# A change to a kernel

A Trainium2 kernel in Tile. Each change is traced through the code before it is run; then its result is given, and at the end why.

## The inputs

From the reference program:

~~~python
D_MODEL = 1024
BATCH = 1
SEQ = 256
DEPTH = 2
CTX_LEN = 256
GRID_W = 64
HEAD_DIM = D_MODEL // 16
N_FOURIER_GROUPS = 4
N_NA_HEADS = 4
N_GLA_HEADS = 4
N_GQA_HEADS = 4
N_GQA_KV_HEADS = 2
GQA_GROUP = N_GQA_HEADS // N_GQA_KV_HEADS
GLA_DK = HEAD_DIM // 2
GLA_DV = HEAD_DIM
GLA_GATE_RANK = 16
GLA_TAU = 16.0
GLA_CHUNK = 64
NA_ROWS = 8
NA_COLS = 16
Q_BLOCK = 128
D_FF = 256 * ((8 * D_MODEL // 3 + 255) // 256)
ROPE_THETA = 10000.0
EPS = 1e-6
N_MOD = 9
W_FOURIER = N_FOURIER_GROUPS * HEAD_DIM
W_NA = N_NA_HEADS * HEAD_DIM
W_GLA = N_GLA_HEADS * GLA_DV
W_GQA = N_GQA_HEADS * HEAD_DIM
D_MIX = W_FOURIER + W_NA + W_GLA + W_GQA
D_IN = sum(w for _, w in IN_LAYOUT)
MEM_LEN = 256
ROPE_THETA_2 = 500000.0
MLA_HEADS = 8
MLA_NOPE = 64
MLA_ROPE = 32
MLA_V = 64
MLA_Q_LORA = 384
MLA_KV_LORA = 256
DIFF_HEADS = 8
DIFF_D = 64
DIFF_ROT = DIFF_D // 4
MEM_HEADS = 4
MEM_HD = 128
N_BRANCH = 3
D_FF_2 = 4 * D_MODEL
DEEPNORM_ALPHA = (2 * DEPTH) ** 0.25
LN_EPS = 1e-5
def setup_inputs(seed=0):
    out = dict(first_inputs(seed))
    for name, value in second_inputs(seed + 1).items():
        if name != "x":
            out[name + "_2"] = value
    return out
def setup_inputs(seed=0):
    import zlib
    import numpy as np
    out = dict(_drawn_inputs(seed))
    spreads = {}
    factors = {'na_q_norm': 8.0,
     'na_k_norm': 8.0,
     'na_rpb': 8.0,
     'gla_w_gate_f': 3.041,
     'gla_b_gate_f': 8.0,
     'gla_w_gate_b': 3.152,
     'gla_b_gate_b': 8.0,
     'gla_norm': 3.786,
     'gqa_q_norm': 8.0,
     'gqa_k_norm': 8.0,
     'b_gate_2': 8.0,
     'mla_q_norm_2': 8.0,
     'mla_kv_norm_2': 8.0,
     'diff_subln_2': 8.0}
    for name, (base, spread) in spreads.items():
        noise = np.random.default_rng([zlib.crc32(name.encode()), seed]).standard_normal(out[name].shape)
        drawn = base * np.exp(spread * noise) if base else spread * noise
        out[name] = jnp.asarray(drawn.astype(out[name].dtype))
    for name, factor in factors.items():
        out[name] = (out[name] * factor).astype(out[name].dtype)
    return out
~~~

## The kernel

This version passes the check below. Parts that the changes do not touch are left out, as marked.

~~~python
import math
from contextlib import ExitStack
from types import SimpleNamespace
import numpy as np
import concourse.bacc as bacc
import concourse.bass as bass
import concourse.tile as tile
from concourse import mybir
from concourse.bass_utils import run_bass_kernel_spmd
F32 = mybir.dt.float32
F32R = mybir.dt.float32r
I32 = mybir.dt.int32
U8 = mybir.dt.uint8
# ... lines 14 to 17 left out
P = 128
D = 1024
KD = D // P
S = 256
DEPTH = 2
# ... lines 23 to 27 left out
NFF2 = D_FF2 // P
EPS = 1e-6
LN_EPS = 1e-5
ALPHA = (2 * DEPTH) ** 0.25
# ... lines 32 to 38 stand in the diff
CST = {}
# ... lines 40 to 46 stand in the diff
NCST = _cst_layout()
FST = {"bcs": (0, 256), "cl": (256, 768), "sl": (768, 1280)}
VEC1 = ["na_q", "na_k", "gqa_q", "gqa_k", "gla_n", "bgf", "bgb"]
NV1 = len(VEC1)
# ... lines 51 to 53 left out
def build(nc, tc, A, out, tap=None, upto=99):
# ... lines 55 to 57 left out
def _build(ctx, nc, tc, A, out, tap, upto):
    act = nc.scalar.activation
    V = nc.vector
    mm = nc.tensor.matmul
    pool = lambda name, bufs=1, c=ctx, **k: c.enter_context(tc.tile_pool(name=name, bufs=bufs, **k))
    cp = pool("cp")
    wp = pool("wp", 1)
    pp = pool("pp", space=PSUM)
    BANKS = dict(mm=3, s=2, pt=1, po=1, pl=1)
    def PM(name, tag="mm"):
        return pp.tile([P, 512], F32, name=name, tag=tag, bufs=BANKS[tag])
# ... lines 69 to 71 left out
    C = {k: cst[:, a:b] for k, (a, b) in CST.items()}
# ... lines 73 to 75 left out
    xx = [x_all[:, d] for d in range(KD)]
    both = lambda t: t.unsqueeze(1).to_broadcast([P, 2, S])
    r2 = lambda t: t.rearrange("p (a b) -> p a b", b=256)
    WB, HB = 4, 4
    loaded = []
    def raw_panel(srcs, n, new=lambda: wp.tile([P, 1024], F32, name="w", tag="w", bufs=WB)):
        out = []
        for src in srcs:
            kc = src.shape[0] // P
            k0, step = 0, kc
            while k0 < kc:
                w = new()
                if k0 == 0:
                    step = -(-kc // -(-kc * n // w.shape[1]))
                k1 = min(kc, k0 + step)
                w = w[:, : (k1 - k0) * n].rearrange("p (k n) -> p k n", n=n)
                loaded.append(nc.sync.dma_start(out=w, in_=src[k0 * P:k1 * P].rearrange("(k p) n -> p k n", p=P)))
                out.append(w)
                k0 = k1
        return out
# ... lines 96 to 101 stand in the diff
        for w in raw_panel(srcs, n):
            kc = w.shape[1]
            h = wp.tile([P, 1024], F32R, name="wh", tag="wh", bufs=HB)[:, : kc * n].rearrange("p (k n) -> p k n", n=n)
            o = wp.tile([P, 1024], F32R, name="wl", tag="wl", bufs=HB)[:, : kc * n].rearrange("p (k n) -> p k n", n=n)
            split(w, h, o)
            for k in range(kc):
                hs.append(h[:, k])
                ls.append(o[:, k])
# ... lines 110 to 116 left out
    def lin_T(ps, pan, sel, H, c0, c1, step=512):
        ph, pl = pan
# ... lines 119 to 122 left out
    def lin_tok(ps, pan, sel, H, t0):
        ph, pl = pan
# ... lines 125 to 144 left out
    def log_sigmoid(ps, n, m, tp, biases=(0.0,)):
# ... lines 146 to 153 left out
        V.tensor_tensor(out=m, in0=m, in1=e, op=ALU.subtract)
    def rs_tiles(tp):
        return [tp.tile([P, 512], F32, name=n, tag="rs", bufs=2) for n in ("rsy", "rst")]
    def rstd(p, tiles, eps=EPS):
# ... lines 158 to 161 left out
        V.tensor_tensor(out=t, in0=y, in1=y, op=ALU.mult)
        V.scalar_tensor_tensor(out=t, in0=p, scalar=eps, in1=t, op0=ALU.add, op1=ALU.mult)
        V.scalar_tensor_tensor(out=t, in0=t, scalar=-3.0, in1=y, op0=ALU.add, op1=ALU.mult)
        return t
    flow = []
    def scores(parts, tp, bias=None):
# ... lines 168 to 180 left out
        V.tensor_reduce(out=nm, in_=s[:, :o].rearrange("p (m n) -> p m n", m=m), axis=AX.X, op=ALU.max, negate=True)
# ... lines 182 to 185 left out
        V.reciprocal(out=sm, in_=sm)
        return p, sm, n
    def transposed(p, nb, tp):
        pt = PM("pt", "pt")
# ... lines 190 to 194 left out
    def weights(parts, tp, bias=None):
# ... lines 196 to 206 left out
    def mem_values(l, M, t0, dst):
        for c in range(2):
# ... lines 209 to 212 left out
            act(out=r2(dst).rearrange("p (t c) n -> p t c n", c=2)[:, :, c], in_=r2(ps), func=AF.Copy)
    c1 = ExitStack()
    bp = c1.enter_context(tc.tile_pool(name="bp", bufs=1))
    z_all = cp.tile([P, KD, S], F32, name="z_all")
    zz = [z_all[:, d] for d in range(KD)]
    seqs = (x_all, z_all)
    fst = bp.tile([P, 1280], F32, name="fst")
    axial = bp.tile([P, 512], F32, name="axial")
    vec1 = bp.tile([P, DEPTH, NV1], F32, name="vec1")
    nc.gpsimd.dma_start(out=vec1, in_=A["vec1"])
# ... lines 223 to 229 stand in the diff
        for t, n in ((x_all, "xT"), (z_all, "ctxT")):
            nc.sync.dma_start(out=t[:, d:d + 4], in_=A[n][d * P:(d + 4) * P].rearrange("(k p) n -> p k n", p=P))
    sc = bp.tile([P, KD, 32], F32, name="sc")
    V.memset(sc, 0.0)
    other_table(act(out=sc[:, :, 2:4], in_=cc, func=AF.Tanh, scale=0.5))
    V.scalar_tensor_tensor(out=cc, in0=sc[:, :, 2:4], scalar=1.0, in1=cc, op0=ALU.add, op1=ALU.mult)
    V.memset(sc[:, :, 2:4], 0.0)
    act(out=sc[:, :, 0:2], in_=cc, func=AF.Copy, scale=0.5)
    gv = bp.tile([P, DEPTH, NV1], F32, name="gv")
    V.tensor_scalar(out=gv, in0=vec1, scalar1=-0.5, scalar2=None, op0=ALU.mult)
# ... lines 240 to 262 stand in the diff
        V.tensor_tensor(out=m, in0=m, in1=bmod[:, l, a:b].unsqueeze(2).to_broadcast([P, b - a, 2]), op=ALU.add)
        for i in range(9):
            u, v = max(a, 8 * i), min(b, 8 * i + 8)
            if u >= v:
                continue
            m = mods[l][:, u:v, :]
            if i in (1, 4, 7):
                V.tensor_scalar(out=m, in0=m, scalar1=1.0, scalar2=-0.5, op0=ALU.add, op1=ALU.mult)
            elif i in (2, 8):
                V.tensor_scalar(out=m, in0=m, scalar1=0.25, scalar2=None, op0=ALU.mult)
    def mvec(l, i, d, s):
# ... lines 274 to 290 stand in the diff
        if dp == 0:
            V.tensor_tensor(out=acc, in0=sq[:, :S], in1=sq[:, S:], op=ALU.add)
        elif dp < 3:
            for j in range(2):
                V.tensor_tensor(out=acc, in0=acc, in1=sq[:, j * S:j * S + S], op=ALU.add)
    def gathered(ps, acc, sq, dp):
        for i, src in enumerate([acc] if dp == 2 else [sq[:, :S], sq[:, S:]]):
            mm(ps[:, :S], C["oD"], src, start=dp == 2, stop=i == 1)
    class Norm:
        def __init__(self, l, ish, isc, ahead):
            self.args = l, ish, isc
            self.ahead = ahead
            self.ps, self.t, self.H = {}, None, ([], [])
        def add(self, dp, *ss):
            for s in ss:
                if self.t is None:
                    self.t = rs_tiles(mp)
                sq = tmp("sq")
                acc = self.t[1][:, s * S:s * S + S]
                act(out=r2(sq), in_=seqs[s][:, 2 * dp:2 * dp + 2], func=AF.Square)
                gather(acc, sq, dp)
                if dp >= 2:
                    if dp == 2:
                        self.ps[s] = PM("pn", ("pl", "pt")[s])
                    gathered(self.ps[s], acc, sq, dp)
# ... lines 316 to 320 left out
        def rstd(self, s):
            if s == 0:
                ln_exp_table()
            return rstd(self.ps[s][:, :S], [i[:, s * S:s * S + S] for i in self.t])
        def place(self):
            if not self.H[0]:
                self.h, self.l = ([mp.tile([P, 2, 512], F32R, name=n, tag=n, bufs=4) for _ in range(4)] for n in ("hh", "hl"))
                for i, ts in enumerate((self.h, self.l)):
                    self.H[i].extend(t[:, j] for t in ts for j in range(2))
        def apply(self, s, y, dps=range(4)):
            l, ish, isc = self.args
            self.place()
# ... lines 333 to 351 stand in the diff
                continue
            for j in range(2):
                y = PM("y")
                lin_T(y[:, :nseq * S], pn, cols(j * P, j * P + P), G, 0, nseq * S)
                for s in range(nseq):
                    residual(l, i, 2 * dp + j, y[:, s * S:s * S + S], s)
            if norm and dp:
                norm.add(dp - 1, *range(nseq))
        if not norm:
# ... lines 361 to 377 left out
    def ffn(l, n, H, first, igate, nseq, norm, side=None, step=256):
        w1, w3, w2 = (A[f"ffn{n}_w{i}"][l] for i in (1, 3, 2))
        n = nseq * S
        G = ([], [])
        def hidden(c0, c1, step=512):
            for c in range(c0, c1, 2):
                if c == 0:
                    p1, p3 = first
                else:
                    p1 = panel(w1[:, c * P:(c + 2) * P])
# ... lines 388 to 395 stand in the diff
                    us.append(u)
                for j in range(2):
                    u = us[j]
                    th = tmp("th")
                    other_table(act(out=th[:, :n], in_=u[:, :n], func=AF.Tanh, scale=0.5))
# ... lines 401 to 424 left out
        V.scalar_tensor_tensor(out=dst, in0=dst, scalar=gain, in1=y, op0=ALU.mult, op1=ALU.mult)
    def mixing(l, H, first, last, side=None):
# ... lines 427 to 435 left out
        T = SimpleNamespace()
# ... lines 437 to 442 left out
        def gla_in():
# ... lines 444 to 456 left out
            for k in range(KD):
                g = 32 * (k % 4)
                for i in range(2):
                    mm(ps[g:g + 32], wt[:, k], H[i][k].bitcast(F32), start=k < 4 and i == 0, stop=k >= 4 and i == 1,
                       tile_position=(0, g))
            gt = tmp("gt")
            act(out=gt, in_=ps, func=AF.Copy)
            BC = []
            for dr in range(2):
                pg = PM("pg", "pl")
                mm(pg, wg[:, l, dr, :], gt, start=True, stop=True)
                bias = vec1[:, l, 5 + dr:6 + dr]
                a, e = gslab("ga"), gslab("ge")
# ... lines 470 to 479 stand in the diff
            pan = wpan("gla_v")
            gvt = []
            for t in range(2):
# ... lines 483 to 485 left out
                o = gslab("gvt")
                act(out=o, in_=ps, func=AF.Copy)
                gvt.append(o)
            T.gla_v = lambda tb, a, b: gvt[tb // 2][:, (tb % 2) * 256 + a:(tb % 2) * 256 + b]
            T.gla = gq, gk, *BC
        def gla():
# ... lines 492 to 499 left out
            pt = PM("pkz", "pl")
# ... lines 501 to 506 left out
            for dr in range(2):
                for b in range(2):
                    mm(pst[:, dr * 256:(dr + 1) * 256], kt[:, (2 * dr + b) * P:(2 * dr + b + 1) * P], gla_v(2 + b, 0, 256),
                       start=b == 0, stop=b == 1)
            st = gslab("st")
            V.tensor_tensor(out=st.rearrange("p (a b) -> p a b", a=2), in0=pst.rearrange("p (a b) -> p a b", a=2),
                            in1=C["blk"].unsqueeze(1).to_broadcast([P, 2, 256]), op=ALU.mult)
            qx = gslab("qx")
            act(out=qx[:, :256], in_=bb[:, :256], func=AF.Exp, scale=TAU)
            act(out=qx[:, 256:], in_=cc_[:, :256], func=AF.Exp, scale=TAU)
            V.tensor_tensor(out=qx.rearrange("p (a b) -> p a b", a=2), in0=qx.rearrange("p (a b) -> p a b", a=2),
# ... lines 518 to 527 stand in the diff
                    qm = mp.tile([P, 2, 4, P], F32, name="qm", tag="qm", bufs=1)
                    for h in range(4):
                        dst = qm[:, :, h, :]
                        v = src.rearrange("p (b t) -> p b t", t=P)
                        if h % 2 == 0:
                            V.tensor_scalar(out=dst, in0=v, scalar1=C["hm"][:, h:h + 1], scalar2=None, op0=ALU.mult)
                        else:
                            act(out=dst, in_=v, func=AF.Copy, scale=C["hm"][:, h:h + 1])
                    return qm
                def level(B):
                    hf = B // 2
                    nb = 256 // B
                    d = mp.tile([P, 2, 256], F32, name="dl", tag="d2", bufs=2)
                    v4 = lambda t: t.rearrange("p (n t h) -> p n t h", t=2, h=hf)
                    b4, c4 = v4(bs), v4(cs)
                    dq, dk = v4(d[:, 0]), v4(d[:, 1])
                    bm = b4[:, :, 0, hf - 1:hf].to_broadcast([P, nb, hf])
                    cm = c4[:, :, 1, 0:1].to_broadcast([P, nb, hf])
                    V.tensor_tensor(out=dq[:, :, 1], in0=b4[:, :, 1], in1=bm, op=ALU.subtract)
                    V.tensor_tensor(out=dq[:, :, 0], in0=c4[:, :, 0], in1=cm, op=ALU.subtract)
                    V.tensor_tensor(out=dk[:, :, 0], in0=bm, in1=b4[:, :, 0], op=ALU.subtract)
                    V.tensor_tensor(out=dk[:, :, 1], in0=cm, in1=c4[:, :, 1], op=ALU.subtract)
                    act(out=d, in_=d, func=AF.Exp, scale=TAU)
# ... lines 551 to 579 stand in the diff
                        dst = po[:, qb * P:(qb + 1) * P]
                        if s == 0:
                            for dr in range(2):
                                mm(dst, st[:, dr * 256 + j * P:dr * 256 + j * P + P],
                                   qx[:, dr * 256 + qb * P:dr * 256 + (qb + 1) * P], start=dr == 0, stop=False)
                        for kb in range(2):
# ... lines 586 to 592 stand in the diff
                yield
        def na_in():
            pan = wpan("na_q")
# ... lines 596 to 621 left out
        def na():
            nq, nk, na_v = T.nq, T.nk, T.na_v
            new_out(slab, 2, 3)
            for hp in range(2):
                bts = []
                for j in range(2):
                    bt = mp.tile([P, 512], F32, name="rpb", tag="rpb", bufs=2)
# ... lines 629 to 631 left out
                for qb in range(2):
# ... lines 633 to 637 left out
                    po = PM("po", "po")[:, :P]
# ... lines 639 to 645 left out
            for qb in range(2 if zq else 0):
# ... lines 647 to 651 left out
                po = PM("po", "po")[:, :256]
# ... lines 653 to 661 left out
        def gqa_in():
            gqt = mp.tile([P, 3, 512], F32, name="gqt", tag="gqt", bufs=1)
# ... lines 664 to 677 left out
            pt = PM("pvt", "pt")
# ... lines 679 to 694 left out
        def gqa():
            gqt, qv = T.gqt, T.qv
            new_out(slab, 6, 7)
            for kv in range(2):
                r = slice(64 * kv, 64 * kv + 64)
                for z in range(2 if zq else 1):
                    for qb in range(2):
# ... lines 702 to 705 left out
                        else:
                            pt = weights([(gqt[r, c, w], gqt[r, 2, 256:]) for c in range(2)], mp)
                            at = lambda c, b: pt[:, (2 * c + b) * P:(2 * c + b + 1) * P]
                        po = PM("po", "po")[:, :P]
# ... lines 710 to 765 left out
        todo = {f.__name__: f() for f in (gla_in, gla, na_in, na, gqa_in, gqa, gate, fourier, gla_out)}
# ... lines 767 to 774 left out
    def _block2(c2):
        xp = c2.enter_context(tc.tile_pool(name="x2", bufs=1))
        mp = c2.enter_context(tc.tile_pool(name="b2", bufs=1))
        big = lambda name, dt=F32: mp.tile([P, 8, 256], dt, name=name, tag="big", bufs=7)
        med = lambda name, dt=F32: mp.tile([P, 1024], dt, name=name, tag="med", bufs=8)
        tmp = lambda name="t": mp.tile([P, 512], F32, name=name, tag="tmp", bufs=3)
        x2 = lambda dp: x_all[:, 2 * dp:2 * dp + 2]
# ... lines 782 to 797 stand in the diff
            a = VEC2[name][0] + k
            return (v2 if scaled else vec2)[:, l, a:a + 1]
        for l in range(DEPTH):
# ... lines 801 to 803 left out
        def tables2():
            nlam = mp.tile([P, DEPTH], F32, name="nlam")
# ... lines 806 to 857 left out
        def rms2(raws, mat, l, name, hi, lo):
            n = len(raws)
            pq = PM("prm", "pl")
            for k, r in enumerate(raws):
                sq = tmp("sq2")[:, :256]
                act(out=sq, in_=r, func=AF.Square)
                mm(pq[:, :256], C[mat], sq, start=k == 0, stop=k == n - 1)
            y = rstd(pq[:, :256], rs_tiles(mp))
            for k, r in enumerate(raws):
                t = tmp("rm2")[:, :256]
# ... lines 868 to 875 stand in the diff
                    ps = PM("pls", "pt")
                    for d in range(2):
# ... lines 878 to 884 stand in the diff
                    src = src.rearrange("p a b -> p (a b)")
                    acc = self.t[0][:, i * S:i * S + S]
                    gather(acc, src, dp)
                    if dp >= 2:
                        gathered(ps, acc, src, dp)
            def finish(self, l, g, b, final):
                t = tmp("lnt")
                m, v = t[:, :S], t[:, S:]
# ... lines 893 to 907 stand in the diff
            pan = lambda o, n=256: panel(W[:, o:o + n])
            def lin2(pn, name, tag="mm"):
                ps = PM(name, tag)
                for j in range(2):
                    lin_T(ps[:, j * 256:j * 256 + 256], pn, cols(j * P, j * P + P), X, 0, 256)
# ... lines 913 to 927 left out
            for c in range(2):
                act(out=mq[:, c * 512:c * 512 + 512], in_=lin2(pan(OFF2["mq"] + 256 * c), "pmq"), func=AF.Copy,
                    scale=P ** -0.5)
# ... lines 931 to 967 left out
            for hp in range(4):
                for qb in range(2):
                    w = slice(qb * P, qb * P + P)
                    pt = weights([(q[:96, h, w], K[:96, h]) for h in (2 * hp, 2 * hp + 1)], mp)
                    po = PM("po", "po")[:, :P]
# ... lines 973 to 980 left out
            for hp in range(2):
                for qb in range(2):
                    w = slice(qb * P, qb * P + P)
                    pt = weights([(mq[:, 256 * h + qb * P:256 * h + (qb + 1) * P], mk[l][:, 256 * h:256 * h + 256])
                                  for h in (2 * hp, 2 * hp + 1)], mp)
                    po = PM("pmo", "po")[:, :256]
# ... lines 987 to 1009 left out
            for hp in range(4):
                for qb in range(2):
# ... lines 1012 to 1020 left out
                    pt = transposed(p0, 4, mp)
                    po = PM("pdo", "po")[:, :256]
# ... lines 1023 to 1054 left out
            for dp in range(4):
                cs = slice(dp * 256, dp * 256 + 256)
                pd = panel(wb[512:1536, cs])
                ph, pl = panel(wb[0:512, cs], wb[1536:2048, cs])
# ... lines 1059 to 1061 left out
                for j in range(2):
                    d = 2 * dp + j
                    ps = PM("pbm")
                    lin_T(ps[:, :256], (ph[0:4], pl[0:4]), cols(j * P, j * P + P), OM, 0, 256)
                    lin_T(ps[:, 256:], (ph[4:8], pl[4:8]), cols(j * P, j * P + P), OE, 0, 256)
                    m, m2 = tmp("m")[:, :256], tmp("m2")[:, :256]
                    V.tensor_tensor(out=m, in0=G[1][:, d], in1=pd_ps[:, 256 * j:256 * j + 256], op=ALU.mult)
                    for br, o in ((0, 0), (2, 256)):
                        V.tensor_tensor(out=m2, in0=G[br][:, d], in1=ps[:, o:o + 256], op=ALU.mult)
                        V.tensor_tensor(out=m, in0=m, in1=m2, op=ALU.add)
# ... lines 1072 to 1085 stand in the diff
            X = norm.finish(l, "g1", "b1", False)
            for d in range(KD):
                tap("ln1_%d_%d" % (l, d), xx[d])
            hid = {}
            def hidden(g, c0, c1):
# ... lines 1091 to 1093 left out
                for c in range(c0, c1):
                    o = g * 1024 + c * 256
                    ps = lin2(panel(A["mlp_w1_2"][l][:, o:o + 256]), "pm1")
                    t = tmp("rl")
                    act(out=t, in_=ps, func=AF.Relu)
                    V.tensor_tensor(out=t, in0=t, in1=ps, op=ALU.mult)
                    split(r2(t), gh[:, 2 * c:2 * c + 2], gl[:, 2 * c:2 * c + 2])
# ... lines 1101 to 1107 stand in the diff
                if g < 3:
                    hidden(g + 1, 0, 1)
                gh, gl = hid[g]
                GG = ([gh[:, k] for k in range(8)], [gl[:, k] for k in range(8)])
                for dp in range(4):
                    pn = panel(A["mlp_w2_2"][l][g * 1024:g * 1024 + 1024, dp * 256:dp * 256 + 256])
# ... lines 1114 to 1121 left out
            X = norm.finish(l, "g2", "b2", l == DEPTH - 1)
            if l == 0:
                mv.append(med("mv"))
                mem_values(1, M, 0, mv[1])
            for d in range(KD):
                tap("ln2_%d_%d" % (l, d), xx[d])
            if upto == 20 + l:
                return
    def stepper(l, j0, j1, first=None):
# ... lines 1131 to 1142 stand in the diff
    norm = Norm(0, 0, 1, ffn_ahead(0, 1))
    for dp in range(4):
        norm.add(dp, 0, 1)
    ys = [norm.rstd(s) for s in range(2)]
    norm.first = []
    for dp in range(4):
        mod_panels(0, (dp, 4 + dp), **(dict(new=lambda: gslab("wm")) if dp else {}))
        for s in range(2):
            norm.apply(s, ys[s], [dp])
        if dp < 2:
            norm.first.append(panel(norm.ahead[dp]))
    for l in range(DEPTH):
        last = l == DEPTH - 1
        nseq = 1 if last else 2
        side = None if l else stepper(0, 8, 36, lambda: mixing_constants(loaded[-1]))
        now, norm = norm, Norm(l, 3, 4, [A["w_in"][l][:, OFF["gla_qk"]:OFF["gla_qk"] + 256]])
# ... lines 1159 to 1164 left out
        side = None if l else stepper(1, 0, 36)
        MX = mixing(l, norm.H, norm.first, last, side)
        norm = Norm(l, 6, 7, [A["mem_w_kv_2"][0][:, i * 256:i * 256 + 256] for i in range(2)] if last else ffn_ahead(l, 2))
# ... lines 1168 to 1177 left out
        now, norm = norm, None if last else Norm(l + 1, 0, 1, ffn_ahead(l + 1, 1))
# ... lines 1179 to 1194 left out
def _consts():
# ... lines 1196 to 1232 left out
    fr = np.float32(10000.0) ** (-np.arange(16, dtype=np.float32) / np.float32(16))
    ang = np.concatenate([row[:, None] * fr, col[:, None] * fr], -1).astype(np.float32).T.astype(np.float64)
    ax = np.zeros((P, 512))
    for h in range(2):
        ax[64 * h:64 * h + 32, :256] = np.cos(ang)
# ... lines 1238 to 1247 stand in the diff
    cs = np.clip(c - 8, 0, 48)
    inside = (c[None] >= cs[:, None]) & (c[None] < cs[:, None] + 16)
    ri = r[None] - r[:, None] + 7
    ci = np.clip(c[None] - c[:, None] + 15, 0, 30)
    b = np.where(inside, rpb[:, :, ri, ci], np.float32(-1e30))
    return np.ascontiguousarray(b.reshape(DEPTH, 4, 2, P, 256).transpose(0, 1, 3, 2, 4))
def arrays(i):
    f = lambda n: np.asarray(i[n])
    a = {n: f(n) for n in ("w_mod", "ffn1_w1", "ffn1_w3", "ffn1_w2", "w_in", "w_out", "ffn2_w1", "ffn2_w3", "ffn2_w2")}
# ... lines 1257 to 1280 left out
def kernel(**inputs):
    nc = bacc.Bacc("TRN2", target_bir_lowering=False, num_devices=1)
    a = arrays(inputs)
    A = {k: nc.dram_tensor("in_" + k, v.shape, mybir.dt.from_np(v.dtype), kind="ExternalInput").ap() for k, v in a.items()}
# ... lines 1285 to 1289 left out
~~~

## The check

Each version is built for the chip and then run in the instruction-level simulator with its race detector on. The run must end, and the outputs must be finite and agree with the reference within bounds. A version can fail by a data race, a semaphore race, a deadlock, NaN or inf, wrong values, a read of memory that it has not written, or a refusal by the build. The simulator fills memory that was never written with NaN and refuses most reads of bytes that still belong to an earlier tile. Tile gives a tile its slot at its first write; tiles of one tag take their slots in the order in which the code first writes them, while other ready work may be reordered; a deadlock over slots is found when the kernel is built. The race detector takes semaphore waits and drains, with what follows from them, as order. Queue order serves between TensorE's matmuls and transposes, except in the row-tile case below; on another engine it does not order a compute instruction's write after an earlier compute instruction's read, whatever the distance. It also counts as data races, when nothing orders them, two engines on one PSUM bank and 32-partition quadrant, reads included; two matmuls from different row tiles of one tiling mode into one bank and quadrant; and two Pool instructions in which different Q7 cores both read or both write the same 16 partitions, the cores being counted from each operand's start partition. A wait on an engine's compute instruction covers its earlier compute instructions. Most reads of SBUF or PSUM bytes last written under another tensor's name are refused, padding included.

## Change 1, to the kernel above

~~~diff
--- before.py
+++ after.py
@@ -32,7 +32,7 @@
 OFF = dict(fourier=0, na_q=256, na_k=512, na_v=768, gla_qk=1024, gla_v=1280, gla_r=1536,
            gates=1792, gqa_q=1824, gqa_kv=2080)
 OFF2 = dict(c=0, dq=672, dk=1696, dv=2720, mq=3744, gates=4256)
-LEVELS = [64, 32, 16, 8, 4, 2]
+LEVELS = [16, 8, 4, 2]
 NMASK = len(LEVELS) + 1
 ORDER = [("gla_in", 9), ("na_in", 9), ("na", 99), ("gla", 99), ("gqa_in", 9), ("gqa", 99), ("fourier", 9), ("gate", 9),
          ("gla_out", 9)]
@@ -40,7 +40,7 @@
 def _cst_layout():
     o = 0
     for name, w in (("ident", 128), ("oD", 128), ("eps", 2), ("hm", 4), ("inv", 4), ("b64", 128), ("o384", 128),
-                    ("o256", 128), ("o128", 128), ("blk", 256), ("one", 256)):
+                    ("o256", 128), ("o128", 128), ("blk", 256), ("one", 1)):
         CST[name] = (o, o + w)
         o += w
     return o
@@ -96,6 +96,9 @@
     def split(src, hi, lo):
         act(out=hi, in_=src, func=AF.Copy)
         V.tensor_tensor(out=lo, in0=src, in1=hi.bitcast(F32), op=ALU.subtract)
+    def biased_split(src, b, hi, lo):
+        act(out=hi, in_=src, func=AF.Identity, bias=b)
+        V.scalar_tensor_tensor(out=lo, in0=src, scalar=b, in1=hi.bitcast(F32), op0=ALU.add, op1=ALU.subtract)
     def panel(*srcs):
         n = srcs[0].shape[1]
         hs, ls = [], []
@@ -223,7 +226,7 @@
     bmod = bp.tile([P, DEPTH, 72], F32, name="bmod")
     nc.gpsimd.dma_start(out=bmod, in_=A["b_mod"])
     wg = bp.tile([P, DEPTH, 2, P], F32, name="wg")
-    masks = bp.tile([P, NMASK, P], U8, name="masks")
+    masks = bp.tile([P, NMASK, 32], U8, name="masks")
     cc = bp.tile([P, KD, 2], F32, name="cc")
     nc.sync.dma_start(out=cc, in_=A["cc"])
     for d in range(0, KD, 4):
@@ -240,23 +243,23 @@
     V.tensor_scalar(out=gv[:, :, 0:1], in0=gv[:, :, 0:1], scalar1=0.125, scalar2=None, op0=ALU.mult)
     V.tensor_scalar(out=gv[:, :, 2:3], in0=gv[:, :, 2:3], scalar1=0.125, scalar2=None, op0=ALU.mult)
     mods = [bp.tile([P, 72, 2], F32, name=f"mod{l}") for l in range(DEPTH)]
-    def mod_panels(l, js, **kw):
+    def mod_panels(l, js, n=1, **kw):
         for j in js:
-            w = raw_panel([A["w_mod"][l][:, j * 256:(j + 1) * 256]], 256, **kw)
+            w = raw_panel([A["w_mod"][l][:, j * 256:(j + n) * 256]], 256 * n, **kw)
             ps = PM("pmod", "s")
             for k, wk in enumerate(t[:, i] for t in w for i in range(t.shape[1])):
                 g = 32 * (k % 4)
-                mm(ps[g:g + 32, :256], sc[:, k, :], wk, start=k < 4, stop=k >= 4, tile_position=(0, g))
-            rows = bp.tile([P, 256], F32, name="mrow", tag="mrow", bufs=1)
-            act(out=rows, in_=ps[:, :256], func=AF.Copy)
+                mm(ps[g:g + 32, : 256 * n], sc[:, k, :], wk, start=k < 4, stop=k >= 4, tile_position=(0, g))
+            rows = mp.tile([P, 512], F32, name="mrow", tag="rpb", bufs=2)
+            act(out=rows[:, : 256 * n], in_=ps[:, : 256 * n], func=AF.Copy)
             pt = PM("pmt", "pt")
-            for b in range(2):
+            for b in range(2 * n):
                 nc.tensor.transpose(pt[:, b * P:(b + 1) * P], rows[:, b * P:(b + 1) * P], C["ident"])
             V.tensor_reduce(
-                out=mods[l][:, 2 * j:2 * j + 2, :],
-                in_=pt[:, :256].rearrange("p (b g s) -> p b s g", b=2, g=4)[:, :, 0:2, :],
+                out=mods[l][:, 2 * j:2 * (j + n), :],
+                in_=pt[:, : 256 * n].rearrange("p (b g s) -> p b s g", b=2 * n, g=4)[:, :, 0:2, :],
                 axis=AX.X, op=ALU.add)
-            mod_finish(l, j, j + 1)
+            mod_finish(l, j, j + n)
     def mod_finish(l, j0, j1):
         a, b = 2 * j0, 2 * j1
         m = mods[l][:, a:b, :]
@@ -274,17 +277,16 @@
         return mods[l][:, 8 * i + d, s:s + 1]
     mp = c1.enter_context(tc.tile_pool(name="mp", bufs=1))
     slab = lambda name, dt=F32: mp.tile([P, 512], dt, name=name, tag="slab", bufs=10)
-    gslab = lambda name, dt=F32: mp.tile([P, 512], dt, name=name, tag="gslab", bufs=12)
+    gslab = lambda name, dt=F32: mp.tile([P, 512], dt, name=name, tag="gslab", bufs=10)
     tmp = lambda name="t": mp.tile([P, 512], F32, name=name, tag="tmp", bufs=3)
     def mixing_constants(after):
         loads = []
         for t, n in ((cst[:, first:], A["cst"][:, first:]), (vec2, A["vec2"]), (wg, A["wg"]), (fst, A["fst"]),
                      (axial, A["axial"])):
             loads.append(nc.sync.dma_start(out=t, in_=n))
-        for m0, m1 in ((0, 4), (4, NMASK)):
-            mi = mp.tile([P, 512], I32, name="mi", tag="tmp", bufs=3).rearrange("p (m t) -> p m t", t=P)[:, : m1 - m0]
-            loads.append(nc.sync.dma_start(out=mi, in_=A["masks"][:, m0:m1]))
-            V.tensor_copy(out=masks[:, m0:m1], in_=mi)
+        mi = mp.tile([P, 512], I32, name="mi", tag="tmp", bufs=3)[:, : NMASK * 32].rearrange("p (m t) -> p m t", t=32)
+        loads.append(nc.sync.dma_start(out=mi, in_=A["masks"]))
+        V.tensor_copy(out=masks, in_=mi)
         for i in loads:
             behind(i, after)
     def gather(acc, sq, dp):
@@ -333,19 +335,19 @@
             o = slice(s * S, s * S + S)
             for dp in dps:
                 t = tmp("ht")
-                V.tensor_tensor(out=r2(t), in0=seqs[s][:, 2 * dp:2 * dp + 2], in1=both(y), op=ALU.mult)
                 for j in range(2):
                     d, w = 2 * dp + j, t[:, j * S:j * S + S]
-                    act(out=w, in_=w, func=AF.Identity, scale=mvec(l, isc, d, s), bias=mvec(l, ish, d, s))
-                split(r2(t), self.h[dp][:, :, o], self.l[dp][:, :, o])
+                    V.scalar_tensor_tensor(out=w, in0=seqs[s][:, d], scalar=mvec(l, isc, d, s), in1=y, op0=ALU.mult,
+                                           op1=ALU.mult)
+                    biased_split(w, mvec(l, ish, d, s), self.h[dp][:, j, o], self.l[dp][:, j, o])
     def residual(l, i, d, ps, s):
         V.scalar_tensor_tensor(out=seqs[s][:, d], in0=ps, scalar=mvec(l, i, d, s), in1=seqs[s][:, d], op0=ALU.mult,
                                op1=ALU.add)
     def project(l, i, src, G, nseq, norm=None, side=None):
         held = []
         for dp in range(4):
-            if side:
-                side()
+            if side and dp % 2 == 0:
+                side(2)
             pn = panel(src(dp))
             if norm and nseq == 2 and dp >= 2:
                 held.append(pn)
@@ -388,8 +390,7 @@
                     p3 = panel(w3[:, c * P:(c + 2) * P])
                 us = []
                 if side:
-                    side()
-                    side()
+                    side(2)
                 for j in range(2):
                     u = PM("u")
                     lin_T(u[:, :n], p1, cols(j * P, j * P + P), H, 0, n, step)
@@ -470,10 +471,10 @@
                 log_sigmoid(pg, 512, e, mp, (bias,))
                 for o in (0, 256):
                     if dr == 0:
-                        V.tensor_tensor_scan(out=a[:, o:o + 256], data0=C["one"], data1=e[:, o:o + 256], initial=0.0,
+                        V.tensor_tensor_scan(out=a[:, o:o + 256], data0=C["one"].to_broadcast([P, 256]), data1=e[:, o:o + 256], initial=0.0,
                                              op0=ALU.mult, op1=ALU.add)
                     else:
-                        V.tensor_tensor_scan(out=a[:, o:o + 256][:, ::-1], data0=C["one"], data1=e[:, o:o + 256][:, ::-1],
+                        V.tensor_tensor_scan(out=a[:, o:o + 256][:, ::-1], data0=C["one"].to_broadcast([P, 256]), data1=e[:, o:o + 256][:, ::-1],
                                              initial=0.0, op0=ALU.mult, op1=ALU.add)
                 BC.append(a)
             yield
@@ -518,10 +519,7 @@
                             in1=gq[:, :256].unsqueeze(1).to_broadcast([P, 2, 256]), op=ALU.mult)
             go = T.go = []
             yield
-            bch = lambda m: m.unsqueeze(1).to_broadcast([P, 4, P])
-            h4 = lambda t: t.rearrange("p (h t) -> p h t", h=4)
             for s in range(nT // 256):
-                ST = {}
                 o = 256 * s
                 bs, cs, qs, ks = (t[:, o:o + 256] for t in (bb, cc_, gq, gk))
                 def masked_q(src):
@@ -551,29 +549,44 @@
                     V.tensor_tensor(out=d[:, 0], in0=d[:, 0], in1=qs, op=ALU.mult)
                     V.tensor_tensor(out=d[:, 1], in0=d[:, 1], in1=ks, op=ALU.mult)
                     return masked_q(d[:, 0]), d[:, 1]
-                def products(qm, ke, other):
+                def products(qm, ke, n, other):
+                    ps = PM("pl", "pl")
                     for kb in range(2):
-                        qb = kb ^ 1 if other else kb
-                        ps = PM("pl", "pl")
-                        mm(ps, ke[:, kb * P:(kb + 1) * P], qm[:, qb].rearrange("p h t -> p (h t)"), start=True, stop=True)
-                        yield kb, qb, ps
-                for B, other in ((256, True), (128, False)):
-                    qm, ke = level(B)
-                    for kb, qb, ps in products(qm, ke, other):
-                        t = gslab("ST")
-                        act(out=t, in_=ps, func=AF.Copy)
-                        ST[kb, qb] = t
+                        for c in range(0, P, n):
+                            o = c ^ n if other else c
+                            mm(ps[c:c + n, 4 * n * kb:4 * n * kb + 4 * n], ke[:, kb * P + c:kb * P + c + n],
+                               qm[:, kb, :, o:o + n], start=True, stop=True)
+                    return ps[:, : 8 * n].rearrange("p (b h t) -> p b h t", b=2, h=4)
+                qm, ke = level(256)
+                ST = []
+                for kb in range(2):
+                    ps = PM("pl", "pl")
+                    mm(ps, ke[:, kb * P:(kb + 1) * P], qm[:, kb ^ 1].rearrange("p h t -> p (h t)"), start=True, stop=True)
+                    t = gslab("ST")
+                    act(out=t, in_=ps, func=AF.Copy)
+                    ST.append(t.rearrange("p (h t) -> p h t", h=4))
+                yield
+                SD = mp.tile([P, 2, 4, P], F32, name="SD", tag="SD", bufs=1)
+                for n in (64, 32):
+                    ps = products(*level(2 * n), n, True)
+                    for c in range(0, P, n):
+                        act(out=SD[c:c + n, :, :, (c ^ n):(c ^ n) + n], in_=ps[c:c + n], func=AF.Copy)
                     yield
+                SQ = mp.tile([P, 256], F32, name="SQ", tag="SQ", bufs=1)
+                SQ = SQ.rearrange("p (b h t) -> p b h t", b=2, h=4)
+                act(out=SQ, in_=products(*level(32), 32, False), func=AF.Copy)
+                yield
+                def put_masked(i, ps):
+                    m = masks[:, i:i + 1, :].unsqueeze(1).to_broadcast([P, 2, 4, 32])
+                    V.copy_predicated(out=SQ, mask=m, data=ps)
                 for i, B in enumerate(LEVELS):
-                    qm, ke = level(B)
-                    for kb, qb, ps in products(qm, ke, False):
-                        V.copy_predicated(out=h4(ST[kb, qb]), mask=bch(masks[:, i, :]), data=h4(ps))
+                    put_masked(i, products(*level(B), 32, False))
                     yield
                 q2 = mp.tile([P, 2, 256], F32, name="q2", tag="d2", bufs=2)[:, 0]
                 V.tensor_scalar(out=q2, in0=qs, scalar1=2.0, scalar2=None, op0=ALU.mult)
-                qm = masked_q(q2)
-                for kb, qb, ps in products(qm, ks, False):
-                    V.copy_predicated(out=h4(ST[kb, qb]), mask=bch(masks[:, NMASK - 1, :]), data=h4(ps))
+                put_masked(NMASK - 1, products(masked_q(q2), ks, 32, False))
+                for c in range(0, P, 32):
+                    act(out=SD[c:c + 32, :, :, c:c + 32], in_=SQ[c:c + 32], func=AF.Copy)
                 for j in range(2):
                     po = PM("pgo", "pl")
                     for qb in range(2):
@@ -586,7 +599,7 @@
                             for e in range(2):
                                 h = 2 * j + e
                                 mm(dst[64 * e:64 * e + 64], gla_v(2 * s + kb, 64 * h, 64 * h + 64),
-                                   ST[kb, qb][:, h * P:(h + 1) * P], start=s == 1 and kb == 0, stop=kb == 1)
+                                   SD[:, kb, h, :] if kb == qb else ST[kb][:, h, :], start=s == 1 and kb == 0, stop=kb == 1)
                     if s == 0:
                         go.append(mp.tile([P, 512], F32, name="go", tag="go", bufs=2))
                     act(out=go[j][:, o:o + 256], in_=po[:, :256], func=AF.Copy)
@@ -782,16 +795,19 @@
         class Parts:
             def __init__(self):
                 self.h, self.l = [], []
-            def add(self, dp):
-                h, o = (xp.tile([P, 2, S], F32R, name=n, tag=n, bufs=4) for n in ("xh", "xl"))
-                split(x2(dp), h, o)
-                self.h += [h[:, 0], h[:, 1]]
-                self.l += [o[:, 0], o[:, 1]]
+            def add(self, d, b=None):
+                h, o = (xp.tile([P, S], F32R, name=n, tag=n, bufs=8) for n in ("xh", "xl"))
+                if b is None:
+                    split(xx[d], h, o)
+                else:
+                    biased_split(xx[d], b, h, o)
+                self.h.append(h)
+                self.l.append(o)
             def __getitem__(self, i):
                 return (self.h, self.l)[i]
         X = Parts()
-        for dp in range(4):
-            X.add(dp)
+        for d in range(KD):
+            X.add(d)
         v2 = mp.tile([P, DEPTH, NV2], F32, name="v2s")
         V.tensor_scalar(out=v2, in0=vec2, scalar1=-0.5, scalar2=None, op0=ALU.mult)
         def vec(l, name, k, scaled=True):
@@ -868,8 +884,8 @@
                 V.scalar_tensor_tensor(out=t, in0=r, scalar=vec(l, name, k), in1=y, op0=ALU.mult, op1=ALU.mult)
                 split(t, hi[:, k], lo[:, k])
         class LayerNorm:
-            def __init__(self):
-                self.d, self.v = PM("pld", "pl"), PM("plv", "po")
+            def __init__(self, factor):
+                self.d, self.v, self.factor = PM("pld", "pl"), PM("plv", "po"), factor
                 self.t = rs_tiles(mp)
             def add(self, dp):
                 if dp == 0:
@@ -878,7 +894,9 @@
                         mm(ps[:, :S], C["o256"], xx[d], start=d == 0, stop=d == 1)
                     self.s = tmp("shift")[:, :S]
                     act(out=self.s, in_=ps[:, :S], func=AF.Copy)
-                V.tensor_tensor(out=x2(dp), in0=x2(dp), in1=both(self.s), op=ALU.subtract)
+                for i in {0: (0, 2, 3), 1: (1,)}.get(dp, ()):
+                    f = self.factor if i >= 2 else 1.0
+                    V.scalar_tensor_tensor(out=x2(i), in0=x2(i), scalar=f, in1=both(self.s), op0=ALU.mult, op1=ALU.subtract)
                 sq = r2(tmp("sql"))
                 act(out=sq, in_=x2(dp), func=AF.Square)
                 for i, (ps, src) in enumerate(((self.d, x2(dp)), (self.v, sq))):
@@ -893,15 +911,17 @@
                 act(out=m, in_=self.d[:, :S], func=AF.Square)
                 V.tensor_tensor(out=v, in0=self.v[:, :S], in1=m, op=ALU.subtract)
                 y = rstd(v, self.t, eps=LN_EPS)
-                V.tensor_tensor(out=m, in0=self.d[:, :S], in1=y, op=ALU.mult)
                 X = None if final else Parts()
                 for dp in range(4):
-                    V.tensor_tensor(out=x2(dp), in0=x2(dp), in1=both(y), op=ALU.mult)
-                    V.tensor_tensor(out=x2(dp), in0=x2(dp), in1=both(m), op=ALU.subtract)
-                    for d in (2 * dp, 2 * dp + 1):
-                        act(out=xx[d], in_=xx[d], func=AF.Identity, scale=vec(l, g, d), bias=vec(l, b, d, False))
-                    if not final:
-                        X.add(dp)
+                    V.tensor_tensor(out=x2(dp), in0=x2(dp), in1=both(self.d[:, :S]), op=ALU.subtract)
+                for dp in range(4):
+                    for j in range(2):
+                        d = 2 * dp + j
+                        V.scalar_tensor_tensor(out=xx[d], in0=xx[d], scalar=vec(l, g, d), in1=y, op0=ALU.mult, op1=ALU.mult)
+                        if not final:
+                            X.add(d, vec(l, b, d, False))
+                for d in range(KD):
+                    act(out=xx[d], in_=xx[d], func=AF.Identity, bias=vec(l, b, d, False))
                 return X
         for l in range(DEPTH):
             W = A["w_in_2"][l]
@@ -1072,14 +1092,15 @@
                     split(m, gmh[:, d], gml[:, d])
             if l == 0:
                 M = memory()
-            norm = LayerNorm()
+            norm = LayerNorm(ALPHA)
             MG = ([gmh[:, k] for k in range(8)], [gml[:, k] for k in range(8)])
             for dp in range(4):
                 pn = panel(A["w_out_2"][l][:, dp * 256:dp * 256 + 256])
                 ps = PM("pwo")
                 for j in range(2):
                     lin_T(ps[:, 256 * j:256 * j + 256], pn, cols(j * P, j * P + P), MG, 0, 256)
-                V.scalar_tensor_tensor(out=x2(dp), in0=x2(dp), scalar=ALPHA, in1=r2(ps), op0=ALU.mult, op1=ALU.add)
+                V.scalar_tensor_tensor(out=x2(dp), in0=x2(dp), scalar=ALPHA if dp < 2 else 1.0, in1=r2(ps), op0=ALU.mult,
+                                       op1=ALU.add)
                 if dp:
                     norm.add(dp - 1)
             norm.add(3)
@@ -1101,7 +1122,7 @@
             if l == 0:
                 mk.append(med("mk"))
                 mem_keys((panel(A["mem_w_kv_2"][1][:, i * 256:i * 256 + 256]) for i in range(2)), M, 0, mk[1])
-            norm = LayerNorm()
+            norm = LayerNorm(1.0)
             hidden(0, 0, 1)
             for g in range(4):
                 hidden(g, 1, 4)
@@ -1131,12 +1152,21 @@
         todo = list(range(j0, j1))
         if first:
             todo.insert(4, None)
-        def side():
+        places = []
+        def place():
+            places.append(None)
+            tag = ('qm', 'SD', 'gqt', 'w')[(len(places) - 1) % 4]
+            if tag == "w":
+                return wp.tile([P, 1024], F32, name="w", tag="w", bufs=WB)
+            return mp.tile([P, 1536 if tag == "gqt" else 1024], F32, name="wm", tag=tag, bufs=1)[:, :1024]
+        def side(n=1):
             if todo and todo[0] is None:
                 todo.pop(0)
                 first()
             elif todo:
-                mod_panels(l, [todo.pop(0)])
+                n = min(n, todo.index(None) if None in todo else len(todo))
+                mod_panels(l, [todo[0]], n, **(dict(new=place) if n > 1 else {}))
+                del todo[:n]
         return side
     def ffn_ahead(l, n):
         return [A[f"ffn{n}_w{i}"][l][:, :2 * P] for i in (1, 3)]
@@ -1238,10 +1268,11 @@
         ax[64 * h + 32:64 * h + 64, :256] = np.cos(ang)
         ax[64 * h:64 * h + 32, 256:] = -np.sin(ang)
         ax[64 * h + 32:64 * h + 64, 256:] = np.sin(ang)
-    m = np.zeros((P, NMASK, P), np.int32)
+    m = np.zeros((P, NMASK, 32), np.int32)
+    p, q = p[:, None] % 32, np.arange(32)[None]
     for i, B in enumerate(LEVELS):
-        m[:, i] = (p[:, None] // B == p[None] // B)
-    m[:, NMASK - 1] = np.eye(P)
+        m[:, i] = p // B == q // B
+    m[:, NMASK - 1] = p == q
     return c, f.astype(np.float32), ax.astype(np.float32), m
 def _rpb_layout(rpb):
     r, c = np.arange(256) // 64, np.arange(256) % 64
~~~

### Trace

1. Hunks in order.
- `LEVELS` drops 64 and 32, so `NMASK` goes from 7 to 5. Constant `one` is 1 wide.
- `biased_split` is new (ScalarE Identity with bias, then a VectorE scalar_tensor_tensor).
- `masks` becomes `[P, 5, 32]` U8.
- `mod_panels` takes `n` panels. Its `rows` move from `bp` to `mp` tag `rpb` (2 slots). Bank tags are `s` and `pt`.
- `gslab` has 10 slots instead of 12. The mask load becomes one `tmp` tile.
- `Norm.apply` is fused. `project` and `ffn` call `side(2)`.
- The scans use a broadcast `one`.
- `gla`: `products` now writes column tiles in one `pl` bank. New tiles are `SD` and `SQ`; `ST` is a list of two.
- `Parts` has 8+8 tiles `[P, S]`. `LayerNorm` takes a factor and a new order; `finish` is rewritten.
- `stepper` gains `place`, over tags `qm`, `SD`, `gqt`, `w`.
- Host masks are rebuilt at 32 wide.

2. Masks. `mi` uses 5*32 = 160 of 512 words and is loaded from `A["masks"]`, shape `(P, 5, 32)`. The host builds `p = p[:, None] % 32` and `q` 0..31, which gives `[128, 32]` per mask. `V.tensor_copy(out=masks, in_=mi)` has equal shapes. Closed.

3. Scan. `C["one"].to_broadcast([P, 256])` is a step-0 read of a one-column constant. Does the constant still fill? `CST` and `NCST` come from the same layout; the fill in `_consts` is left out. A repeated source element is harmless on VectorE.

4. `biased_split`. hi = round(src+b), lo = (src+b)-hi, with the same `b` as a `[P,1]` F32 pointer scalar in SBUF. Both outputs are F32R tiles, as `split` writes them. In `apply`, w = x*scale*y, and the bias follows inside the split. That is the old scale*(x*y)+bias. `self.h[dp][:, j, o]` is `[P, 256]`, matching `w`. Closed.

5. `mod_panels`, n=2. raw_panel: kc=8, tile width 1024, 8*512/1024 = 4 tiles, step 2. The four `place` calls yield `qm`, `SD`, `gqt`, `w`, each once per panel group, so no single-slot tag is asked for twice in one group. The matmuls write `ps[g:g+32, :512]`, one full bank, with k=0..3 starting each quadrant and k=4..7 stopping. Four transposes fill `pt[:, :512]`. The reduction views it as b=4, g=4, s=32, keeping s 0..1, and writes `mods[l][:, 2*j:2*j+4, :]`, shape `[P,4,2]`. `mod_finish(l, j, j+2)` covers the same four chunks. At n=1 the old numbers return. `mp` is opened before the first call. Closed.

6. Stepper arithmetic. Layer 0 holds 8..35 with `None` at index 4. The first two `side(2)` calls take 8,9 and 10,11; the third runs `mixing_constants`; then 12,13 and so on. D_FF = 2816 gives 11 pairs, so the 11 `ffn` calls do 20 panels, and the two `side(2)` calls of one `project` do 4 more: 24 of 28 with one `project`. Before, 26 single calls did 25 of 28, again with one `project`. Does j=35 go unwritten? The earlier count also fell short by three in the printed calls, so left-out lines must finish the list; whether they loop until empty or make a fixed number of calls is not shown. This stays an open risk without a printed fault.

7. `rpb` sharing. `na` holds two `rpb` tiles per `hp`, and `mrow` can come between if `side` runs in mixing. A cycle would need a yield inside the `qb` loop with a bias tile still to be read; the yields of `na` are left out. The bias enters at scores, ahead of the `pt` bank that `mrow` feeds, so a cycle is not shown.

8. `products`, n=64. Destination `ps[c:c+64, 256*kb:256*kb+256]`, c=0,64; stationary is 64 columns of `ke`, moving `qm[:, kb, :, o:o+64]` is 4*64 = 256 columns. kb=1 ends at column 512, one bank. n=32: c=0..96, 128 columns each, ending at 256. K is 128 throughout, so no different row tiles meet. Does `start=True` for kb=1 destroy kb=0? The Trainium skill's PSUM page says first_mm clears bits over bank and quadrant but not data, and each of these groups is one matmul, so nothing is lost. Operands are fp32, as before.

9. Tile position. The c=32 and c=96 writes carry no `tile_position`, while `mod_panels` gives `(0, g)` explicitly. The Trainium skill's TensorE page allows column positions 0/32/64/96 taken from where the output starts. `mm(dst[64 * e:64 * e + 64], ...)` shows that an offset output is derived at 64. Whether the builder derives 96 is not printed; a build refusal remains the largest open risk here.

10. Coverage of `SD`. A key row in block c gets queries c^64 (64 columns), c^32 (32 columns), and its own 32 from `SQ`: 64+32+32 = 128 for both kb and all h. So no element is read unwritten. `level(128)`, `level(64)` and `level(32)` are the right factors; masks 16, 8, 4, 2 and identity then overwrite within 32. For kb != qb, `ST[kb]` was made with `qm[:, kb ^ 1]`, so it matches the query block. Local `o` in `products` does not disturb the outer `o`.

11. `copy_predicated`. Mask `[P,1,1,32]` is broadcast to `[P,2,4,32]`; out and data have the same shape. Data is the only PSUM input. Closed.

12. `gslab`. Names live in `gla`: gq, gk, bb, cc_, two gvt, st, qx = 8, plus two ST = 10. The second `s` reuses slots released after the first `s`'s output matmuls. The old total was 8+4 = 12. It fits exactly. Space: SD 4096 + SQ 1024 against 4096 (gslab), 1024 (mrow), 1020 (one) and 736 (masks) freed, a net fall.

13. `LayerNorm`. `add(0)` comes after residual dp=1. There x2(0), x2(2) and x2(3) are shifted, the last two as ALPHA*x - s, and the later residual uses scalar 1.0. x2(1) is shifted at `add(1)`. Each is shifted once, ahead of its square. The second norm uses factor 1.0; its residual lines are left out, but ALPHA there would belong to an earlier `g`.

14. `finish`. x - d, then x*g*y, equals the old (x*y - d*y)*g. `both(self.d[:, :S])` is one PSUM input to VectorE. The split adds the bias before `xx` gets it, and the final Identity loop applies it once; Tile orders that write after the reads. `Parts` keeps 8 tiles of `[P,S]` per tag, the same bytes and lifetimes.

15. Weighing. Every printed shape, coverage and formula closes. The open points are the implied column tile at partition 96 (build refusal), the stepper's one-panel lag (unwritten `mods`), and `rpb` sharing (deadlock), in that order; none follows from printed lines. The riskiest new access is the assembled `SD` read, closed by `act(out=SD[c:c + 32, :, :, c:c + 32], ...)`. The forecast is a pass.

Verdict before the run: it passes the check (chance of passing: 64 in 100).

### Result

The version passed the check.

## Why change 1 passed

A near version deadlocked:

~~~text
DeadlockException: Deadlock detected!
Tile dl_4483 (needed by I-4484, InstTensorTensor from kernel.py::542) is waiting for a slot of tag 'd2' of pool 'mp' (bufs=2); all of that tag's slots are held by dl_4441, dl_4463.
Tile ST_4456 (needed by I-4457, InstActivation from kernel.py::564) is waiting for a slot of tag 'gslab' of pool 'mp' (bufs=8); all of that tag's slots are held by ga_3612, ga_3624, gk_3468, gq_3467, gvt_3715, gvt_3766, qx_4437, st_4435.
Tile pl_4458 (needed by I-4459, InstMatmult from kernel.py::562) is waiting for a slot of tag 'pl' (without tag= or offset=, a tile's tag is its name) of pool 'pp' (bufs=1); all of that tag's slots are held by pl_4454.
[cut]
~~~

From that version to this one (the hunks that bear on the fault; 14 others are left out):

~~~diff
--- before.py
+++ after.py
@@ -275,5 +278,5 @@
     mp = c1.enter_context(tc.tile_pool(name="mp", bufs=1))
     slab = lambda name, dt=F32: mp.tile([P, 512], dt, name=name, tag="slab", bufs=10)
-    gslab = lambda name, dt=F32: mp.tile([P, 512], dt, name=name, tag="gslab", bufs=8)
+    gslab = lambda name, dt=F32: mp.tile([P, 512], dt, name=name, tag="gslab", bufs=10)
     tmp = lambda name="t": mp.tile([P, 512], F32, name=name, tag="tmp", bufs=3)
     def mixing_constants(after):
~~~

The deciding place is the slots of tag `gslab` of pool `mp` in `gla`. Eight slabs are live when the first key block is stored: `gq`, `gk`, two `ga`, two `gvt`, `st` and `qx`. Two `ST` slabs follow, so ten slots are needed, and `tag="gslab", bufs=10` gives exactly ten.

The near version had `bufs=8`. Its message lists those eight as holders, while `ST_4456` (I-4457) waits. That activation would empty `pl_4454`, the only `pl` bank, so `pl_4458` waits too. `dl_4441` is likely still held for the second key block's matmul, I-4459, with `dl_4463` the next level's tile, so `dl_4483` cannot get a `d2` slot.

None of the eight can be released first. At s=0 the output matmuls read `st`, `qx` and the first `gvt` slab, and the code puts them after the `ST` writes; `gq`, `gk`, the `ga` slabs and the second `gvt` slab are needed again at s=1. At s=1 `st` and `qx` are no longer read, so there is slack.

The deciding rule comes from the message and the pool's slot counts: a tile waits until a slot of its tag is released. The kernel before change 1 held four `ST` slabs on the same eight and had twelve slots.

On a chip. No chip run of this version is shown, and a pass in the simulator leaves that open.

The trace in hindsight. Step 12 decided it: eight live slabs plus two `ST` make ten against ten slots. Its space figures recount: 5120 bytes added, 6876 freed. 

Step 3 (the constant's fill), step 6 (remaining side calls), step 7 (yields of `na`) and step 13 (second residual) rested on left-out lines; step 9 left the builder's handling of partition 96 open. The pass settles these for build and simulator: the column tile was accepted, no unwritten `mods` were read, and `rpb` sharing did not deadlock.

To carry over. When a change cuts a tag's slots and the tiles kept under it together, recount every slab still needed later at the moment the last new one is first written; here eight held plus two stored blocks required exactly ten.
